# A change to a kernel

A Trainium2 kernel in Tile. Each change is traced through the code before it is run; then its result is given, and at the end why.

## The inputs

From the reference program:

~~~python
D_MODEL = 1024
BATCH = 1
SEQ = 1024
DEPTH = 1
N_META = 16
GRID_W = 64
EXPAND = 2
D_MIX = EXPAND * D_MODEL
GLA_WIDTH = D_MIX // 2
GLA_HEADS = 4
GLA_DV = GLA_WIDTH // GLA_HEADS
GLA_DK = GLA_DV // 2
GLA_KEY_WIDTH = GLA_HEADS * GLA_DK
GLA_GATE_RANK = 16
GLA_TAU = 16.0
GLA_CHUNK = 64
NA_WIDTH = D_MIX - GLA_WIDTH
NA_HEAD_DIM = 64
NA_HEADS = NA_WIDTH // NA_HEAD_DIM
NA_WIN_H_MAX = 8
NA_WIN_W = 16
RMS_EPS = 1e-6
IN_SPLIT_WIDTHS = (GLA_KEY_WIDTH, GLA_KEY_WIDTH, GLA_WIDTH, GLA_GATE_RANK, GLA_GATE_RANK, GLA_WIDTH,
                   NA_WIDTH, NA_WIDTH, NA_WIDTH, NA_WIDTH)
D_IN_PROJ = sum(IN_SPLIT_WIDTHS)
kernel_name = "hybrid_gla_natten_meta_encoder"
_drawn_inputs = setup_inputs
def setup_inputs(seed: int = 0) -> dict:
    key = jax.random.key(seed)
    ks = jax.random.split(key, 16)
    f32 = jnp.float32
    nrm = lambda k, s, sc: jax.random.normal(k, s, f32) * sc
    return {
        "x": nrm(ks[0], (BATCH, SEQ, D_MODEL), 1.0),
        "meta_tokens": nrm(ks[1], (N_META, D_MODEL), 1.0),
        "norm_g": 1.0 + nrm(ks[2], (DEPTH, D_MODEL), 0.02),
        "w_in": nrm(ks[3], (DEPTH, D_MODEL, D_IN_PROJ), D_MODEL ** -0.5),
        "w_decay_fwd": nrm(ks[4], (DEPTH, GLA_GATE_RANK, GLA_KEY_WIDTH), GLA_GATE_RANK ** -0.5),
        "b_decay_fwd": nrm(ks[5], (DEPTH, GLA_KEY_WIDTH), 0.1),
        "w_decay_bwd": nrm(ks[6], (DEPTH, GLA_GATE_RANK, GLA_KEY_WIDTH), GLA_GATE_RANK ** -0.5),
        "b_decay_bwd": nrm(ks[7], (DEPTH, GLA_KEY_WIDTH), 0.1),
        "gla_out_norm_g": 1.0 + nrm(ks[8], (DEPTH, GLA_DV), 0.02),
        "q_norm_g": 1.0 + nrm(ks[9], (DEPTH, NA_HEAD_DIM), 0.02),
        "k_norm_g": 1.0 + nrm(ks[10], (DEPTH, NA_HEAD_DIM), 0.02),
        "rpb": nrm(ks[11], (DEPTH, NA_HEADS, 2 * NA_WIN_H_MAX - 1, 2 * NA_WIN_W - 1), 0.02),
        "meta_bias": nrm(ks[12], (DEPTH, NA_HEADS, N_META), 0.02),
        "w_out": nrm(ks[13], (DEPTH, D_MIX, D_MODEL), D_MIX ** -0.5),
    }
def setup_inputs(seed=0):
    import zlib
    import numpy as np
    out = dict(_drawn_inputs(seed))
    spreads = {}
    factors = {'norm_g': 3.417,
     'b_decay_fwd': 4.758,
     'b_decay_bwd': 4.898,
     'gla_out_norm_g': 7.612,
     'q_norm_g': 8.0,
     'k_norm_g': 8.0,
     'rpb': 8.0,
     'meta_bias': 8.0}
    for name, (base, spread) in spreads.items():
        noise = np.random.default_rng([zlib.crc32(name.encode()), seed]).standard_normal(out[name].shape)
        drawn = base * np.exp(spread * noise) if base else spread * noise
        out[name] = __import__('jax').numpy.asarray(drawn.astype(out[name].dtype))
    for name, factor in factors.items():
        out[name] = (out[name] * factor).astype(out[name].dtype)
    return out
~~~

## The kernel

This version passes the check below. Parts that the changes do not touch are left out, as marked.

~~~python
import heapq
from contextlib import ExitStack
import concourse.bass as bass
import concourse.tile as tile
from concourse import mybir
from concourse._compat import with_exitstack
F32 = mybir.dt.float32
F32R = mybir.dt.float32r
U32 = mybir.dt.uint32
AF = mybir.ActivationFunctionType
OP = mybir.AluOpType
AX = mybir.AxisListType
PSUM = bass.MemoryType.PSUM
DRAM = bass.MemoryType.DRAM
EPS = 1e-6
BIG = 1.0e30
NKB = 8
NPAIR = 8
BLK = 132
MSLOT = 32
START_BLOCK = (0, 1, 3, 5)
NW = 9
class Sched:
    def __init__(self):
        self.pe = 0.0
        self.heap = []
        self.n = 0
        self.filler = None
        self.done = set()
        self.fill = 0.0
    def defer(self, ns, fn):
        state = []
        def once():
            if not state:
                state.append(1)
                fn()
        self.n += 1
        heapq.heappush(self.heap, (self.pe + ns, self.n, once))
        return once
    def adv(self, ns):
        self.pe += ns
        while self.heap and self.heap[0][0] <= self.pe:
            heapq.heappop(self.heap)[2]()
    def flush(self):
        while self.heap:
            heapq.heappop(self.heap)[2]()
    def step_filler(self):
        if self.filler is None:
            return False
        try:
            c = next(self.filler)
        except StopIteration:
            self.filler = None
            return False
        self.adv(c)
        self.fill += c
        return True
    def until(self, key):
        while key not in self.done:
            if not self.step_filler():
                self.flush()
                assert key in self.done, key
# ... lines 63 to 102 left out
):
    nc = tc.nc
    pe, dve, act, pool, sp = nc.tensor, nc.vector, nc.scalar, nc.gpsimd, nc.sync
    S = Sched()
    ctx.enter_context(tc.manual_schedule())
    def f32(ap):
        return ap.bitcast(F32)
    psum = ctx.enter_context(tc.tile_pool(name="psum", bufs=2, space=PSUM))
    dram = ctx.enter_context(tc.tile_pool(name="dram", bufs=1, space=DRAM))
    con = ctx.enter_context(tc.tile_pool(name="con", bufs=1))
    wp = ctx.enter_context(tc.tile_pool(name="wp", bufs=NW))
    shr = ctx.enter_context(tc.tile_pool(name="shr", bufs=4))
    upool_cm = tc.tile_pool(name="upool", bufs=1, side="right")
    upool = upool_cm.__enter__()
    o_scr = dram.tile([16, 128, 1024], F32, name="o_scr")
    v_scr = dram.tile([4, 1024, 256], F32, name="v_scr")
    def ps_tile(tag, name, bufs):
        return psum.tile([128, 512], F32, tag=tag, name=name, bufs=bufs)
    ident = con.tile([128, 128], F32, name="ident")
    epsm = con.tile([128, 8], F32, name="epsm")
    pool.memset(epsm, -0.5)
    gk_t = con.tile([128, 1], F32, name="gk_t")
    qkg_t = con.tile([128, 2], F32, name="qkg_t")
    def rstd(dst, ss, inv_n, eng_n):
        pool.tensor_scalar(dst, ss, inv_n, EPS, OP.mult, OP.add)
        pool.tensor_tensor(dst, dst, epsm[: dst.shape[0], :eng_n], OP.pow)
    pieces = []
    def add_block(key, aps, pack=1):
        pieces.extend((key, i, pack, a) for i, a in enumerate(aps))
# ... lines 132 to 144 left out
    NRAW = 5
    def piece_dma(j):
        if j < len(pieces):
            a = pieces[j][3]
            t = wp.tile([128, 512], F32, tag="raw", name=f"raw{j}", bufs=NRAW)
            sp.dma_start(t[:, : a.shape[1]], a)
            raw[j] = t
    def piece_split(j):
        if j < len(pieces):
            key, i, pack, a = pieces[j]
            n = a.shape[1]
            wh = wp.tile([128, 512], F32R, tag="wh", name=f"wh{j}")
            wl = wp.tile([128, 512], F32R, tag="wl", name=f"wl{j}")
# ... lines 158 to 169 left out
    def pump():
        piece_split(nsplit[0])
        nsplit[0] += 1
    uh = upool.tile([128, NKB, 1024], F32R, name="uh")
    ul = upool.tile([128, NKB, 1024], F32R, name="ul")
    um = upool.tile([128, NKB, 48], F32R, name="um")
    def zt_tile(name, pool_=None):
        if pool_ is not None:
            return pool_.tile([128, 1024], F32, tag="zt2", name=name, bufs=2)
        return shr.tile([128, 1024], F32, tag="zt", name=name, bufs=3)
    gbc = zt_tile("gbc")
    xt = {}
    def x_load(b, q):
        t = zt_tile(f"x{b}")
        if b == 8:
            q.dma_start(t[:16], meta)
        else:
            q.dma_start(t, xp[b])
        xt[b] = t
# ... lines 189 to 191 left out
    for j in range(NRAW):
        piece_dma(j)
    act.dma_start(ident, c_ident)
    act.dma_start(qkg_t, qkg)
    dve.tensor_tensor(gk_t, qkg_t[:, 0:1], qkg_t[:, 1:2], OP.mult)
    dve.tensor_scalar(gk_t, gk_t, 0.125, None, OP.mult)
    pool.memset(f32(um[:, :, 16:32]), 0.0)
    def u_vec(b):
        n = 16 if b == 8 else 128
        t = xt[b]
        j0 = ps_tile("ps", f"j0_{b}", 2)
        j1 = ps_tile("ps", f"j1_{b}", 2)
        st = shr.tile([128, 4], F32, tag="ust", name=f"ust{b}", bufs=2)
        act.activation(j0[:n], t[:n, :512], AF.Square, accum_out=st[:n, 0:1])
        act.activation(j1[:n], t[:n, 512:], AF.Square, accum_out=st[:n, 1:2])
        dve.tensor_tensor(st[:n, 2:3], st[:n, 0:1], st[:n, 1:2], OP.add)
        rstd(st[:n, 3:4], st[:n, 2:3], 1.0 / 1024, 1)
        dve.scalar_tensor_tensor(t[:n], t[:n], st[:n, 3:4], gbc[:n], OP.mult, OP.mult)
    def u_pe(b):
        n = 16 if b == 8 else 128
        t = xt.pop(b)
        for half in range(2):
            pt = ps_tile("pp", f"upt{b}_{half}", 2)
            for kk in range(4):
                k = 4 * half + kk
                pe.transpose(pt[:, kk * n : kk * n + n], t[:n, k * 128 : k * 128 + 128], ident[:n, :n])
            src = pt[:, : 4 * n].rearrange("p (k n) -> p k n", k=4)
            ks = slice(4 * half, 4 * half + 4)
            if b == 8:
                act.activation(um[:, ks, 0:16], src, AF.Copy)
                dve.tensor_tensor(um[:, ks, 32:48], src, f32(um[:, ks, 0:16]), OP.subtract)
            else:
                cs = slice(b * 128, b * 128 + 128)
                act.activation(uh[:, ks, cs], src, AF.Copy)
                dve.tensor_tensor(ul[:, ks, cs], src, f32(uh[:, ks, cs]), OP.subtract)
        S.adv(900)
    def mm3(ps, ah, al, bh, bl, start, stop):
        pe.matmul(ps, ah, bh, start=start, stop=False)
        pe.matmul(ps, ah, bl, start=False, stop=False)
        pe.matmul(ps, al, bh, start=False, stop=stop)
    def natural(key, b, c0, c1, pump_last=False):
        ps = ps_tile("pd", f"pn_{key[0]}{key[1]}_{b}", 2)
        cs = slice(b * 128, b * 128 + 128)
        for k in range(NKB):
            while (key, k) not in split:
                pump()
            wh, wl, last = split[(key, k)]
            mm3(ps[:, : c1 - c0], uh[:, k, cs], ul[:, k, cs], wh[:, c0:c1], wl[:, c0:c1], k == 0, k == NKB - 1)
            if pump_last and last:
                pump()
            yield 3 * (c1 - c0) / 2.4
        return ps
    def transposed(key, half, c0, pump_last=False):
        ps = ps_tile("pd", f"pz_{key[0]}{key[1]}_{c0}_{half}", 2)
        ts = slice(half * 512, half * 512 + 512)
        for k in range(NKB):
            while (key, k) not in split:
                pump()
            wh, wl, last = split[(key, k)]
            ws = slice(c0, c0 + 128)
            mm3(ps, wh[:, ws], wl[:, ws], uh[:, k, ts], ul[:, k, ts], k == 0, k == NKB - 1)
            if pump_last and last:
                pump()
            yield 648
        return ps
    def meta_natural(key, c0, c1):
        ps = ps_tile("pd", f"pm_{key[0]}{key[1]}", 2)
        for k in range(NKB):
            while (key, k) not in split:
                pump()
            wh, wl, last = split[(key, k)]
            pe.matmul(ps[:48, : c1 - c0], um[:, k, :], wh[:, c0:c1], start=k == 0, stop=False)
            pe.matmul(ps[:48, : c1 - c0], um[:, k, :], wl[:, c0:c1], start=False, stop=k == NKB - 1)
            yield 2 * max(107.0, (c1 - c0) / 2.4)
        return ps
    def seq_view(ap):
        return ap.rearrange("p (r b c) -> p b r c", r=16, b=8, c=8)
    zt = {}
    def gate_evac(ps, dst, half):
        act.activation(
            seq_view(dst)[:, 4 * half : 4 * half + 4],
            ps.rearrange("p (b r c) -> p b r c", b=4, r=16, c=8),
            AF.Copy,
        )
    na_stack = ExitStack()
    nap = na_stack.enter_context(tc.tile_pool(name="nap", bufs=1))
    K1 = [nap.tile([128, 9, BLK], F32R, name=f"K1_{a}") for a in range(2)]
    K2 = [nap.tile([128, 9, BLK], F32R, name=f"K2_{a}") for a in range(2)]
    Q2 = [[nap.tile([128, 256], F32R, name=f"Q2_{a}{e}") for e in range(2)] for a in range(2)]
    V0 = nap.tile([128, 8, 128], F32, name="V0")
    V1 = nap.tile([128, 8, 128], F32, name="V1")
    MB = nap.tile([128, 16, 36], F32R, name="MB")
    kmr = nap.tile([128, 36], F32, name="kmr")
    def na_static():
# ... lines 286 to 308 left out
        for lo in (0, 64):
            dve.tensor_copy(MB[lo : lo + 16], mbv[lo : lo + 16])
        mh = shr.tile([128, 1024], F32R, tag="zt", name="mh", bufs=3)
        mhv = mh[:, 0:576].rearrange("p (h m) -> p h m", h=16)
        for lo in (32, 96):
            dve.tensor_copy(mhv[lo : lo + 32], mbv[lo : lo + 32])
            dve.tensor_tensor(MB[lo : lo + 32], mbv[lo : lo + 32], f32(mhv[lo : lo + 32]), OP.subtract)
    nat, vnat, kvm = {}, {}, {}
    def dense_na(p):
        key = ("na", p)
        vn = nap.tile([128, 8, 128], F32, tag="vnat", name=f"vnat{p}")
        vnat[p] = vn
        nat[p] = []
        def tile_evac(ps, b):
            sq = nap.tile([128, 256], F32, tag="sq", name=f"sq{p}_{b}", bufs=2)
            ss = nap.tile([128, 4], F32, tag="ss", name=f"ss{p}_{b}", bufs=2)
            act.activation(sq, ps[:, 0:256], AF.Square)
            act.activation(vn[:, b, :], ps[:, 256:384], AF.Copy)
            dve.tensor_reduce(ss, sq.rearrange("p (a d) -> p a d", a=4), AX.X, OP.add)
            rstd(ss, ss, 1.0 / 64, 4)
            def fin():
                qk = nap.tile([128, 256], F32, tag="nat", name=f"nat{p}_{b}", bufs=12)
                dve.tensor_tensor(
                    qk.rearrange("p (a d) -> p a d", a=4),
                    ps[:, 0:256].rearrange("p (a d) -> p a d", a=4),
                    ss[:, :, None].to_broadcast([128, 4, 64]),
                    OP.mult,
                )
                nat[p].append(qk)
            S.defer(2200, fin)
        for b in range(8):
            if p == 0:
                if b + 1 < 8:
                    u_vec(b + 1)
                if b == 7:
                    na_static()
                    wt_load(0)
                    wt_load(1)
            ps = yield from natural(key, b, 0, 384)
            tile_evac(ps, b)
            if b == 2:
                ps = yield from meta_natural(key, 128, 384)
                kv = nap.tile([16, 256], F32, tag="kvm", name=f"kvm{p}", bufs=1)
                tmp = nap.tile([16, 256], F32, tag="kvt", name=f"kvt{p}", bufs=1)
                sm = nap.tile([16, 2], F32, tag="kvs", name=f"kvs{p}", bufs=1)
                act.activation(tmp, ps[32:48, 0:256], AF.Copy)
                dve.tensor_tensor(kv, ps[0:16, 0:256], tmp, OP.add)
                act.activation(tmp[:, 0:128], kv[:, 0:128], AF.Square)
                dve.tensor_reduce(sm, tmp[:, 0:128].rearrange("p (a d) -> p a d", a=2), AX.X, OP.add)
                rstd(sm, sm, 1.0 / 64, 2)
                def fin_m():
                    dve.tensor_tensor(
                        kv[:, 0:128].rearrange("p (a d) -> p a d", a=2),
                        kv[:, 0:128].rearrange("p (a d) -> p a d", a=2),
                        sm[:, :, None].to_broadcast([16, 2, 64]),
                        OP.mult,
                    )
                S.defer(2200, fin_m)
                kvm[p] = kv
            if p == 0 and b + 1 < 8:
                u_pe(b + 1)
                if b + 3 < 8:
                    x_load(b + 3, sp)
        S.defer(3500, lambda: S.done.add(("nat", p)))
        g = zt_tile(f"ng{p}")
        zt[("ng", p)] = g
        for half in range(2):
            ps = yield from transposed(key, half, 384, pump_last=half == 1)
            gate_evac(ps, g, half)
        act.activation(g, g, AF.Silu)
        yield 0
    def k_prep(p):
        vn, kv = vnat[p], kvm[p]
        sp.dma_start(V0[0:32], vn[0:32])
        sp.dma_start(V0[36:92], vn[32:88])
        sp.dma_start(V1[4:100], vn[32:128])
        for g in range(4):
            for b in (g, g + 4):
                sp.dma_start(V0[32:36, b], kv[4 * g : 4 * g + 4, 128:256])
                sp.dma_start(V1[0:4, b], kv[4 * g : 4 * g + 4, 128:256])
        for b, g in ((2, 3), (7, 0)):
            sp.dma_start(V0[124:128, b], kv[4 * g : 4 * g + 4, 128:256])
            sp.dma_start(V1[100:104, b], kv[4 * g : 4 * g + 4, 128:256])
        pm = ps_tile("pt", f"kmt{p}", 1)
        pe.transpose(pm[:, 0:16], kv[:, 0:128], ident[:16, :16])
        dve.tensor_scalar(
            kmr[:, 0:32].rearrange("p (a m) -> p a m", a=2),
            pm[:, None, 0:16].to_broadcast([128, 2, 16]),
            gk_t, None, OP.mult,
        )
        dve.tensor_scalar(kmr[:, 32:36], pm[:, 0:4], gk_t, None, OP.mult)
        km = kmr.rearrange("p (b m) -> p b m", b=9)
        for a in range(2):
            r = slice(64 * a, 64 * a + 64)
            o = slice(64 - 64 * a, 128 - 64 * a)
            ms = slice(MSLOT, MSLOT + 4)
            dve.tensor_copy(K1[a][r, :, ms], km[r])
            dve.tensor_tensor(K2[a][r, :, ms], km[r], f32(K1[a][r, :, ms]), OP.subtract)
            dve.tensor_copy(K2[a][o, :, ms], f32(MB[o, 2 * p + a]).rearrange("p (b m) -> p b m", b=9))
        yield ("w", 110)
        for hb in range(2):
            pt = ps_tile("pp", f"kt{p}_{hb}", 2)
            for bb in range(4):
                pe.transpose(pt[:, bb * 128 : bb * 128 + 128], nat[p][4 * hb + bb][:, 128:256], ident)
            src = pt.rearrange("p (b t) -> p b t", b=4)
            bs = slice(4 * hb, 4 * hb + 4)
            for a in range(2):
                r = slice(64 * a, 64 * a + 64)
                for d0, s0, n in ((0, 0, 32), (36, 32, 96)):
                    act.activation(K1[a][r, bs, d0 : d0 + n], src[r, :, s0 : s0 + n], AF.Copy, scale=gk_t[r])
                    dve.scalar_tensor_tensor(
                        K2[a][r, bs, d0 : d0 + n], src[r, :, s0 : s0 + n], gk_t[r],
                        f32(K1[a][r, bs, d0 : d0 + n]), OP.mult, OP.subtract,
                    )
                o = slice(64 - 64 * a, 128 - 64 * a)
                e0, e1 = 4 * hb, 4 * hb + 4 + hb
                pool.tensor_scalar(K1[a][o, e0:e1], f32(K1[a][r, e0:e1]), 1.0, 0.0, OP.mult, OP.add)
            yield ("w", 430)
    Q1 = {}
    def q_prep(p, i):
        pt = ps_tile("pt", f"qt{p}_{i}", 1)
        for bb in range(2):
            pe.transpose(pt[:, bb * 128 : bb * 128 + 128], nat[p][2 * i + bb][:, 0:128], ident)
        src = pt[:, 0:256].rearrange("p (b r c) -> p b r c", b=2, r=16, c=8)
        def v(ap):
            return ap.rearrange("p (r b c) -> p b r c", r=16, b=2, c=8)
        for a in range(2):
            r = slice(64 * a, 64 * a + 64)
            o = slice(64 - 64 * a, 128 - 64 * a)
            q2 = Q2[a][i % 2]
            q1 = nap.tile([128, 256], F32R, tag=f"Q1_{a}", name=f"Q1_{p}{a}{i}", bufs=2)
            act.activation(v(q2[r]), src[r], AF.Copy)
            dve.tensor_tensor(v(q1[o]), src[r], v(f32(q2[r])), OP.subtract)
            if i == 0:
                dve.tensor_copy(q1[r], f32(q2[r]))
            else:
                pool.tensor_scalar(q1[r], f32(q2[r]), 1.0, 0.0, OP.mult, OP.add)
            Q1[a] = (q1, q2)
    wt = {}
    def wt_load(head):
        if head < 16:
            t = nap.tile([128, 808], F32, tag="wt", name=f"wt{head}", bufs=3)
            sp.dma_start(t, wtab[head])
            wt[head] = t
    def chunks(i, R):
        w = 92 if R == 0 else 100
        if i in (0, 3):
            tail = 128 if R == 0 else 104
            return [(0, w), (w, w), (2 * w, tail)]
        return [(c * w, w) for c in range(4)]
    def qk(p, i, R, a):
        sb = START_BLOCK[i]
        w, k0 = (92, 0) if R == 0 else (100, 32)
        ps = ps_tile("ps", f"s{p}{i}{R}{a}", 2)
        q1, q2 = Q1[a]
        qs = slice(R * 128, R * 128 + 128)
        dst = ps[:, 0 : 4 * w].rearrange("p (b t) -> p b t", b=4)
        pe.matmul(dst, q1[:, qs], K1[a][:, sb : sb + 4, k0 : k0 + w], start=True, stop=False)
        pe.matmul(dst, q2[:, qs], K2[a][:, sb : sb + 4, k0 : k0 + w], start=False, stop=True)
        return ps
    NAT_NS = 8 * 3 * NKB * 160.0 + 2 * NKB * 107.0
    GATE_NS = 2 * NKB * 648.0
    GLA_NS = 4 * NKB * 648.0 + NKB * 214.0 + 2 * NKB * 120.0 + 8 * 3 * NKB * 120.0
    def attn(p):
        yield ("need", ("nat", p))
        yield from k_prep(p)
        q_prep(p, 0)
        yield ("w", 220)
        yield ("gap", 5500)
        units = [(i, R) for i in range(4) for R in range(2)]
        prev = None
        po = {}
        f0 = S.fill
        f1 = (p + 1) * (NAT_NS + GATE_NS) + (NAT_NS if p < 7 else GLA_NS - 9000.0)
        def softmax(u):
            i, R = u
            n = sum(chunks(i, R)[-1])
            mx = nap.tile([128, 4], F32, tag="mx", name=f"mx{p}{i}{R}", bufs=2)
            sm = nap.tile([128, 4], F32, tag="sm", name=f"sm{p}{i}{R}", bufs=2)
            Ps, norms = [], []
            for a in range(2):
                ps = qk(p, i, R, a)
                P = nap.tile([128, 400], F32, tag="P", name=f"P{p}{i}{R}{a}", bufs=4)
                off = (92 if i == 0 else 0) if R == 0 else 404 + (100 if i == 0 else 0)
                dve.tensor_tensor_reduce(
                    P[:, :n], ps[:, :n], wt[2 * p + a][:, off : off + n],
                    1.0, -3.0e38, OP.add, OP.max, mx[:, a : a + 1],
                )
                dve.tensor_scalar(mx[:, 2 + a : 3 + a], mx[:, a : a + 1], -1.0, None, OP.mult)
                act.activation(P[:, :n], P[:, :n], AF.Exp, bias=mx[:, 2 + a : 3 + a], accum_out=sm[:, a : a + 1])
                Ps.append(P)
            def norm(a):
                dve.reciprocal(sm[:, 2 + a : 3 + a], sm[:, a : a + 1])
                r = sm[:, 2 + a : 3 + a]
                if a == 0:
                    dve.tensor_scalar(Ps[a][:, :n], Ps[a][:, :n], r, None, OP.mult)
                else:
                    pool.tensor_scalar(Ps[a][:, :n], Ps[a][:, :n], r, 0.0, OP.mult, OP.add)
            return Ps, [S.defer(1500, lambda: norm(0)), S.defer(2100, lambda: norm(1))]
        def transposes(u, Ps, norm):
            i, R = u
            ch = chunks(i, R)
            PT = []
            for a in range(2):
                norm[a]()
                pp = ps_tile("pp", f"pp{p}{i}{R}{a}", 2)
                for c, (c0, w) in enumerate(ch):
                    pe.transpose(pp[:w, c * 128 : c * 128 + 128], Ps[a][:, c0 : c0 + w], ident)
                t = nap.tile([128, 512], F32, tag="PT", name=f"PT{p}{i}{R}{a}", bufs=3)
                w = ch[0][1]
                act.activation(t[:w, 0:256], pp[:w, 0:256], AF.Copy)
                w = ch[2][1]
                e = 128 * len(ch)
                dve.tensor_copy(t[:w, 256:e], pp[:w, 256:e])
                PT.append(t)
            return PT
        def pv(u, PT):
            i, R = u
            ch = chunks(i, R)
            if i % 2 == 0 and R == 0:
                po[0] = ps_tile("po", f"po{p}{i}", 1)
            u4 = (i % 2) * 2 + R
            V = V0 if R == 0 else V1
            for c, (c0, w) in enumerate(ch):
                for a in range(2):
                    pe.matmul(
                        po[0][64 * a : 64 * a + 64, u4 * 128 : u4 * 128 + 128],
                        V[:w, START_BLOCK[i] + c, 64 * a : 64 * a + 64],
                        PT[a][:w, c * 128 : c * 128 + 128],
                        start=c == 0, stop=c == len(ch) - 1,
                    )
            if u4 == 3:
                i0 = i - 1
                g = zt[("ng", p)]
                gv = g.rearrange("p (r i c) -> p i r c", r=16, i=4, c=16)[:, i0 : i0 + 2]
                dve.tensor_tensor(gv, po[0].rearrange("p (i r c) -> p i r c", i=2, r=16, c=16), gv, OP.mult)
                if i == 3:
                    sp.dma_start(o_scr[8 + p], g)
        for s in range(len(units) + 1):
            PT = None
            if prev is not None:
                PT = transposes(*prev)
# ... lines 551 to 574 left out
    G = {}
    def dense_gz(h):
        key = ("gz", h)
        q = zt_tile(f"gq{h}", gpool[0] if h % 2 else None)
        k = zt_tile(f"gk{h}", gpool[0] if h % 2 else None)
        for half in range(2):
# ... lines 581 to 585 left out
        ps = ps_tile("pd", f"pkm{h}", 2)
        for kk in range(NKB):
            wh, wl, _ = split[(key, kk)]
            pe.matmul(ps[:, 0:48], wh[:, 128:256], um[:, kk, :], start=kk == 0, stop=False)
            pe.matmul(ps[:, 0:16], wl[:, 128:256], um[:, kk, 0:16], start=False, stop=kk == NKB - 1)
            yield 214
        km = shr.tile([128, 32], F32, tag="gkm", name=f"gkm{h}", bufs=2)
        act.activation(km[:, 16:32], ps[:, 32:48], AF.Copy)
        dve.tensor_tensor(km[:, 0:16], ps[:, 0:16], km[:, 16:32], OP.add)
        kmT_g[h] = km
        for half in range(2):
            ps = yield from transposed(key, half, 128, pump_last=half == 1)
            gate_evac(ps, k, half)
        gz[h] = (q, k)
        S.done.add(("gz", h))
        yield 0
    rst = shr.tile([128, 9, 32], F32, tag="rst", name="rst", bufs=1)
    def r_prep():
        RS = G["RS"]
        pool.memset(f32(RS[96:128]), 0.0)
        for b in range(9):
            n = 16 if b == 8 else 128
            pt = ps_tile("pt", f"rt{b}", 1)
            pe.transpose(pt[:32, :n], rst[:n, b], ident[:n, :n])
            if b == 8:
                d = [RS[32 * j : 32 * j + 32, 1024:1040] for j in range(3)]
                s = pt[:32, :16]
            else:
                d = [seq_view(RS[32 * j : 32 * j + 32, 0:1024])[:, b] for j in range(3)]
                s = pt[:32, :128].rearrange("p (r c) -> p r c", r=16)
            act.activation(d[0], s, AF.Copy)
            dve.tensor_tensor(d[1], s, f32(d[0]), OP.subtract)
            act.activation(d[2], s, AF.Copy)
            yield ("w", 107)
            yield ("gap", 800)
    def gv_tile(h, name):
        if h == 0:
            return nap.tile([128, 256], F32, tag="nat", name=name, bufs=12)
        return gpool[0].tile([128, 256], F32, tag="gvst", name=name, bufs=2)
    def dense_gv(h):
        key = ("gv", h)
        n = 288 if h == 0 else 256
        for b in range(8):
            ps = yield from natural(key, b, 0, n, pump_last=b == 7)
            vt = gv_tile(h, f"gvst{h}_{b}")
            act.activation(vt, ps[:, :256], AF.Copy)
            if h == 0:
                act.activation(rst[:, b], ps[:, 256:288], AF.Copy)
            sp.dma_start(v_scr[h].rearrange("(r b c) d -> b r c d", r=16, b=8, c=8)[b], vt)
            if b == 2:
                ps = yield from meta_natural(key, 0, n)
                vm = shr.tile([16, 256], F32, tag="gvm", name=f"gvm{h}", bufs=2)
                tmp = gv_tile(h, f"gvt{h}")
                act.activation(tmp[:16], ps[32:48, :256], AF.Copy)
                dve.tensor_tensor(vm, ps[0:16, :256], tmp[:16], OP.add)
                vm_g[h] = vm
                if h == 0:
                    act.activation(rst[0:16, 8], ps[32:48, 256:288], AF.Copy)
                    dve.tensor_tensor(rst[0:16, 8], ps[0:16, 256:288], rst[0:16, 8], OP.add)
        S.defer(1600, lambda: S.done.add(("gv", h)))
        yield 0
    def dense_gg(h):
        key = ("gg", h)
        g = gpool[0].tile([128, 2, 1024], F32, tag="gt", name=f"gt{h}")
        for f in range(2):
            for half in range(2):
                ps = yield from transposed(key, half, 128 * f, pump_last=f == 1 and half == 1)
                gate_evac(ps, g[:, f], half)
        act.activation(g, g, AF.Silu)
        gts[h] = g
        S.done.add(("gg", h))
        yield 0
    def gla_static():
        gp = gpool[0]
        G["wd"] = [gp.tile([128, 512], F32R, name=f"wd{d}") for d in range(2)]
        G["RS"] = gp.tile([128, 1040], F32R, name="RS")
        G["bd"] = gp.tile([128, 2, 4], F32, name="bd")
        G["gn"] = gp.tile([128, 256], F32, name="gn")
        G["tri"] = gp.tile([128, 2, 128], F32, name="tri")
        G["ones"] = gp.tile([128, 128], F32, name="ones")
        G["wst"] = []
        for d in range(2):
            st = gp.tile([128, 1024], F32, tag="ga", name=f"wdst{d}", bufs=2)
# ... lines 669 to 675 left out
    def wd_prep():
        for d in range(2):
            st, w = G["wst"][d], G["wd"][d]
            pool.memset(f32(w[96:128]), 0.0)
            dve.tensor_copy(w[0:96], st[0:96, 0:512])
            dve.tensor_copy(st[64:96, 512:1024], f32(w[64:96]))
            dve.tensor_tensor(w[64:96], st[64:96, 0:512], st[64:96, 512:1024], OP.subtract)
    T16 = 1.0 / 16.0
    GG_NS = 4 * NKB * 648.0
    SEG_NS = [GG_NS + GLA_NS] * 3 + [GG_NS + 2 * 16 * 4 * 648.0]
    def gla(h):
# ... lines 687 to 690 left out
        km, vm = kmT_g[h], vm_g[h]
        RS, wd, bd, ones = G["RS"], G["wd"], G["bd"], G["ones"]
        v = gp.tile([128, 8, 256], F32, tag="v", name=f"v{h}")
        sp.dma_start(v, v_scr[h].rearrange("(n p) d -> p n d", p=128))
        hs = slice(h * 128, h * 128 + 128)
        Qs, Ks, cs, am = [None, None], [None, None], [None, None], [None, None]
        mt = gp.tile([128, 64], F32, tag="mt", name=f"mt{h}")
        ma, mm_, mg = mt[:, 0:16], mt[:, 16:32], mt[:, 32:48]
        def logsig(ps, d, a, m, n):
            act.activation(a, ps[:, :n], AF.Abs, bias=bd[:, d, h : h + 1])
            dve.tensor_scalar(m, ps[:, :n], bd[:, d, h : h + 1], 0.0, OP.add, OP.min)
        def decay_pe(d):
            a = gp.tile([128, 1024], F32, tag="ga", name=f"ga{h}{d}", bufs=2)
            m = gp.tile([128, 1024], F32, tag="gm", name=f"gm{h}{d}", bufs=2)
            am[d] = (a, m)
            for half in range(2):
                ps = ps_tile(("pp", "ps")[d], f"pdec{h}{d}{half}", 2)
                es = slice(half * 512, half * 512 + 512)
                pe.matmul(ps, wd[d][:, hs], RS[:, es], start=True, stop=True)
                logsig(ps, d, a[:, es], m[:, es], 512)
            act.activation(a, a, AF.Exp, scale=-1.0)
            act.activation(a, a, AF.Ln, bias=1.0)
        def decay_scan(d):
            a, m = am[d]
            dve.tensor_tensor(m, m, a, OP.subtract)
            for n in range(8):
                ns = slice(n * 128, n * 128 + 128)
                s_in, s_out = m[:, ns], a[:, ns]
                if d == 1:
                    s_in, s_out = s_in[:, ::-1], s_out[:, ::-1]
                dve.tensor_tensor_scan(s_out, ones, s_in, 0.0, OP.mult, OP.add)
            av = a.rearrange("p (n t) -> p n t", n=8)
            mv = m.rearrange("p (n t) -> p n t", n=8)
            mid, last = (63, 127) if d == 0 else (64, 0)
            dve.tensor_tensor(mv, av, av[:, :, mid : mid + 1].to_broadcast([128, 8, 128]), OP.subtract)
            c = gp.tile([128, 8], F32, tag=f"c{d}", name=f"c{h}{d}")
            dve.tensor_copy(c, av[:, :, mid])
            if d == 0:
                dve.tensor_tensor(c[:, 1:8], c[:, 1:8], mv[:, 0:7, last], OP.add)
            else:
                dve.tensor_tensor(c[:, 0:7], c[:, 0:7], mv[:, 1:8, last], OP.add)
            Qs[d], Ks[d], cs[d] = a, m, c
        def decay_exp(d):
            act.activation(cs[d], cs[d], AF.Exp, scale=T16)
            act.activation(Qs[d], Ks[d], AF.Exp, scale=T16)
            act.activation(Ks[d], Ks[d], AF.Exp, scale=-T16)
        def decay_mul(d):
            dve.tensor_tensor(Ks[d], Ks[d], k, OP.mult)
            pool.tensor_tensor(Qs[d], Qs[d], q, OP.mult)
        pm = ps_tile("pt", f"pdm{h}", 1)
        pe.matmul(pm[:, 0:16], wd[0][:, hs], RS[:, 1024:1040], start=True, stop=True)
        decay_pe(1)
        logsig(pm, 0, ma, mm_, 16)
        decay_pe(0)
        act.activation(ma, ma, AF.Exp, scale=-1.0)
        act.activation(ma, ma, AF.Ln, bias=1.0)
        yield ("w", 970)
        yield ("gap", 3500)
        decay_scan(1)
        yield ("gap", 3500)
        decay_exp(1)
        decay_scan(0)
        dve.tensor_tensor(mm_, mm_, ma, OP.subtract)
        dve.tensor_tensor_scan(mg, ones[:, 0:16], mm_, 0.0, OP.mult, OP.add)
        dve.tensor_scalar(mt[:, 48:49], mg[:, 15:16], T16, None, OP.mult)
        yield ("gap", 2500)
        decay_mul(1)
        yield ("gap", 1500)
        act.activation(ma, mg, AF.Exp, scale=-T16, bias=mt[:, 48:49])
        decay_exp(0)
        yield ("gap", 500)
        dve.tensor_tensor(ma, ma, km[:, 0:16], OP.mult)
        sf0 = gp.tile([128, 256], F32, tag="tf", name=f"sm{h}", bufs=2)
        SB = gp.tile([128, 8, 256], F32, tag="SB", name=f"SB{h}")
        def state(d, n):
            ns = slice(n * 128, n * 128 + 128)
            pt = ps_tile("pt", f"pk{h}{d}{n}", 1)
            pe.transpose(pt[:, 0:128], Ks[d][:, ns], ident)
            kn = gp.tile([128, 128], F32, tag="kn", name=f"kn{h}{d}{n}", bufs=3)
            act.activation(kn, pt[:, 0:128], AF.Copy)
            def u():
                ps = ps_tile("pp", f"pu{h}{d}{n}", 2)
                pe.matmul(ps[:, 0:256], kn, v[:, n], start=True, stop=True)
                return ps
            return u
        nxt = state(1, 7)
        yield ("w", 107)
        for n in range(7, 0, -1):
# ... lines 779 to 784 left out
            if n < 7:
                T = gp.tile([128, 256], F32, tag="tb", name=f"tb{h}{n}", bufs=2)
# ... lines 787 to 790 left out
            if n == 6:
                pt = ps_tile("pt", f"pkt{h}", 1)
                pe.transpose(pt[:16, 0:128], ma, ident)
                kn_m = gp.tile([16, 128], F32, tag="kmn", name=f"kmn{h}")
# ... lines 795 to 798 left out
                ps = ps_tile("ps", f"pum{h}", 2)
# ... lines 800 to 802 left out
        SF = sf0
# ... lines 804 to 806 left out
        def post(n, po):
            st = gp.tile([128, 2], F32, tag="post", name=f"post{h}{n}", bufs=2)
            on = gp.tile([128, 256], F32, tag="on", name=f"on{h}{n}", bufs=2)
            act.activation(on, po[:, 0:256], AF.Square, accum_out=st[:, 0:1])
            rstd(st[:, 1:2], st[:, 0:1], 1.0 / 256, 1)
            def p1():
                dve.scalar_tensor_tensor(on, po[:, 0:256], st[:, 1:2], G["gn"], OP.mult, OP.mult)
            def p2():
                f1()
                pt = ps_tile("pt", f"po{h}{n}t", 1)
                for f in range(2):
                    pe.transpose(pt[:, f * 128 : f * 128 + 128], on[:, f * 128 : f * 128 + 128], ident)
                og = gp.tile([128, 2, 128], F32, tag="og", name=f"og{h}{n}", bufs=2)
                dve.tensor_tensor(
                    og, pt[:, 0:256].rearrange("p (f t) -> p f t", f=2), gt[:, :, n * 128 : n * 128 + 128], OP.mult
                )
                sp.dma_start(o_scr[2 * h : 2 * h + 2, :, n * 128 : n * 128 + 128].rearrange("f p t -> p f t"), og)
# ... lines 824 to 826 left out
        for n in range(8):
            ns = slice(n * 128, n * 128 + 128)
            u = state(0, n) if n < 7 else None
            pa = ps_tile("ps", f"pa{h}{n}", 2)
            for d in range(2):
                pe.matmul(pa[:, d * 128 : d * 128 + 128], Ks[d][:, ns], Qs[d][:, ns], start=True, stop=True)
            at = gp.tile([128, 128], F32, tag="at", name=f"at{h}{n}", bufs=2)
# ... lines 834 to 842 left out
            if u is not None:
                ps = u()
                T = gp.tile([128, 256], F32, tag="tb", name=f"tf{h}{n}", bufs=2)
                dve.tensor_tensor(T, ps[:, 0:256], SF, OP.add)
                SF = gp.tile([128, 256], F32, tag="tf", name=f"sf{h}{n}", bufs=2)
# ... lines 848 to 856 left out
    def out_proj():
        steps = [(g, n) for g in (2, 3, 0, 1) for n in range(8)]
        ld, oh, ol = {}, {}, {}
        def load(j):
            if j < len(steps):
                g, n = steps[j]
                t = gpool[0].tile([128, 4, 128], F32, tag="oin", name=f"oin{g}_{n}", bufs=3)
                sp.dma_start(t, o_scr[4 * g : 4 * g + 4, :, n * 128 : n * 128 + 128].rearrange("f p t -> p f t"))
                ld[j] = t
        def x_in(n):
            if n < 8:
                sp.dma_start(acc[:, n], x[n * 128 : n * 128 + 128])
        def halves(j):
            if j < len(steps):
                g, n = steps[j]
                t = ld.pop(j)
                o = shr.tile([128, 2, 4, 128], F32R, tag="zt", name=f"oh{g}_{n}", bufs=3)
                oh[j], ol[j] = o[:, 0], o[:, 1]
                act.activation(oh[j], t, AF.Copy)
                dve.tensor_tensor(ol[j], t, f32(oh[j]), OP.subtract)
# ... lines 877 to 880 left out
        acc = ostack.enter_context(tc.tile_pool(name="op", bufs=1, side="right")).tile([128, 8, 1024], F32, name="acc")
# ... lines 882 to 889 left out
                ps = ps_tile("pd", f"pout{g}_{n}_{f}", 2)
# ... lines 891 to 908 left out
    for _ in range(NW):
# ... lines 910 to 912 left out
    def fill_na():
        for p in range(NPAIR):
            yield from dense_na(p)
        yield from dense_gz(0)
        yield from dense_gv(0)
    S.filler = fill_na()
# ... lines 919 to 924 left out
    gpool[0] = gstack.enter_context(tc.tile_pool(name="gp", bufs=1))
    gla_static()
    def fill_gla():
        for h in range(4):
            yield from dense_gg(h)
            if h < 3:
                yield from dense_gz(h + 1)
                yield from dense_gv(h + 1)
        yield from out_proj()
    S.fill = 0.0
    S.filler = fill_gla()
# ... lines 936 to 945 left out
_INS = [
# ... lines 947 to 949 left out
def _layout(i):
# ... lines 951 to 953 left out
    L = {}
# ... lines 955 to 966 left out
    def pack(t):
        return t.reshape(4, 2, 128, 256).transpose(0, 2, 1, 3).reshape(4, 128, 512)
# ... lines 969 to 981 left out
    L["qkg"] = np.stack([np.tile(a[n][0], 2) for n in ("q_norm_g", "k_norm_g")], axis=1)
# ... lines 983 to 986 left out
    for rows, lead, tail in ((list(range(4)) + [None] + list(range(4, 11)), 0, 36), (list(range(-4, 8)), 1, 4)):
# ... lines 988 to 1002 left out
    grp = np.concatenate([np.arange(16), np.arange(16), np.arange(4)])
    L["mbias"] = np.tile(a["meta_bias"][0][:, grp].reshape(1, 576), (128, 1))
# ... lines 1005 to 1035 left out
def kernel(**inputs):
# ... lines 1037 to 1042 left out
    for name in _INS:
        arr = _np.ascontiguousarray(lay[name])
        arrays[f"in_{name}_dram"] = arr
        args.append(nc.dram_tensor(f"in_{name}_dram", arr.shape, mybir.dt.from_np(arr.dtype), kind="ExternalInput").ap())
    args.append(nc.dram_tensor("out_0_dram", (1024, 1024), F32, kind="ExternalOutput").ap())
# ... lines 1048 to 1052 left out
~~~

## The check

Each version is built for the chip and then run in the instruction-level simulator with its race detector on. The run must end, and the outputs must be finite and agree with the reference within bounds. A version can fail by a data race, a semaphore race, a deadlock, NaN or inf, wrong values, a read of memory that it has not written, or a refusal by the build. The simulator fills memory that was never written with NaN and refuses most reads of bytes that still belong to an earlier tile. Tile gives a tile its slot at its first write; tiles of one tag take their slots in the order in which the code first writes them, while other ready work may be reordered; a deadlock over slots is found when the kernel is built.

## Change 1, to the kernel above

~~~diff
--- before.py
+++ after.py
@@ -210,20 +210,21 @@
     def u_pe(b):
         n = 16 if b == 8 else 128
         t = xt.pop(b)
+        if b == 8:
+            hi, lo, ts = um, um, (slice(0, 16), slice(32, 48))
+        else:
+            hi, lo, ts = uh, ul, (slice(b * 128, b * 128 + 128),) * 2
+        src = []
         for half in range(2):
             pt = ps_tile("pp", f"upt{b}_{half}", 2)
             for kk in range(4):
                 k = 4 * half + kk
                 pe.transpose(pt[:, kk * n : kk * n + n], t[:n, k * 128 : k * 128 + 128], ident[:n, :n])
-            src = pt[:, : 4 * n].rearrange("p (k n) -> p k n", k=4)
+            src.append(pt[:, : 4 * n].rearrange("p (k n) -> p k n", k=4))
+            act.activation(hi[:, 4 * half : 4 * half + 4, ts[0]], src[half], AF.Copy)
+        for half in range(2):
             ks = slice(4 * half, 4 * half + 4)
-            if b == 8:
-                act.activation(um[:, ks, 0:16], src, AF.Copy)
-                dve.tensor_tensor(um[:, ks, 32:48], src, f32(um[:, ks, 0:16]), OP.subtract)
-            else:
-                cs = slice(b * 128, b * 128 + 128)
-                act.activation(uh[:, ks, cs], src, AF.Copy)
-                dve.tensor_tensor(ul[:, ks, cs], src, f32(uh[:, ks, cs]), OP.subtract)
+            dve.tensor_tensor(lo[:, ks, ts[1]], src[half], f32(hi[:, ks, ts[0]]), OP.subtract)
         S.adv(900)
     def mm3(ps, ah, al, bh, bl, start, stop):
         pe.matmul(ps, ah, bh, start=start, stop=False)
@@ -255,7 +256,7 @@
             yield 648
         return ps
     def meta_natural(key, c0, c1):
-        ps = ps_tile("pd", f"pm_{key[0]}{key[1]}", 2)
+        ps = ps_tile("pt", f"pm_{key[0]}{key[1]}", 1)
         for k in range(NKB):
             while (key, k) not in split:
                 pump()
@@ -335,7 +336,7 @@
                     OP.mult,
                 )
                 nat[p].append(qk)
-            S.defer(2200, fin)
+            S.defer(1800, fin)
         for b in range(8):
             if p == 0:
                 if b + 1 < 8:
@@ -364,6 +365,7 @@
                         OP.mult,
                     )
                 S.defer(2200, fin_m)
+                sp.dma_start(vm_scr[p], kv[:, 128:256])
                 kvm[p] = kv
             if p == 0 and b + 1 < 8:
                 u_pe(b + 1)
@@ -377,20 +379,32 @@
             gate_evac(ps, g, half)
         act.activation(g, g, AF.Silu)
         yield 0
-    def k_prep(p):
-        vn, kv = vnat[p], kvm[p]
+    vm_scr = dram.tile([NPAIR, 16, 128], F32, name="vm_scr")
+    def v_load(p):
+        vn = vnat[p]
         sp.dma_start(V0[0:32], vn[0:32])
         sp.dma_start(V0[36:92], vn[32:88])
         sp.dma_start(V1[4:100], vn[32:128])
-        for g in range(4):
-            for b in (g, g + 4):
-                sp.dma_start(V0[32:36, b], kv[4 * g : 4 * g + 4, 128:256])
-                sp.dma_start(V1[0:4, b], kv[4 * g : 4 * g + 4, 128:256])
+        vm = vm_scr[p]
+        grp = vm.rearrange("(g m) d -> m g d", g=4)
+        for half in range(2):
+            bs = slice(4 * half, 4 * half + 4)
+            sp.dma_start(V0[32:36, bs], grp)
+            sp.dma_start(V1[0:4, bs], grp)
         for b, g in ((2, 3), (7, 0)):
-            sp.dma_start(V0[124:128, b], kv[4 * g : 4 * g + 4, 128:256])
-            sp.dma_start(V1[100:104, b], kv[4 * g : 4 * g + 4, 128:256])
+            sp.dma_start(V0[124:128, b], vm[4 * g : 4 * g + 4])
+            sp.dma_start(V1[100:104, b], vm[4 * g : 4 * g + 4])
+    def k_prep(p):
+        kv = kvm[p]
         pm = ps_tile("pt", f"kmt{p}", 1)
         pe.transpose(pm[:, 0:16], kv[:, 0:128], ident[:16, :16])
+        srcs = []
+        for hb in range(2):
+            pt = ps_tile("pp", f"kt{p}_{hb}", 2)
+            for bb in range(4):
+                pe.transpose(pt[:, bb * 128 : bb * 128 + 128], nat[p][4 * hb + bb][:, 128:256], ident)
+            srcs.append(pt.rearrange("p (b t) -> p b t", b=4))
+        yield ("w", 970)
         dve.tensor_scalar(
             kmr[:, 0:32].rearrange("p (a m) -> p a m", a=2),
             pm[:, None, 0:16].to_broadcast([128, 2, 16]),
@@ -398,32 +412,31 @@
         )
         dve.tensor_scalar(kmr[:, 32:36], pm[:, 0:4], gk_t, None, OP.mult)
         km = kmr.rearrange("p (b m) -> p b m", b=9)
+        ms = slice(MSLOT, MSLOT + 4)
+        parts = ((0, 0, 32), (36, 32, 96))
+        rows = (slice(0, 64), slice(64, 128))
+        for hb in range(2):
+            bs = slice(4 * hb, 4 * hb + 4)
+            for a in range(2):
+                r = rows[a]
+                for d0, s0, n in parts:
+                    act.activation(K1[a][r, bs, d0 : d0 + n], srcs[hb][r, :, s0 : s0 + n], AF.Copy, scale=gk_t[r])
         for a in range(2):
-            r = slice(64 * a, 64 * a + 64)
-            o = slice(64 - 64 * a, 128 - 64 * a)
-            ms = slice(MSLOT, MSLOT + 4)
+            r, o = rows[a], rows[1 - a]
             dve.tensor_copy(K1[a][r, :, ms], km[r])
             dve.tensor_tensor(K2[a][r, :, ms], km[r], f32(K1[a][r, :, ms]), OP.subtract)
             dve.tensor_copy(K2[a][o, :, ms], f32(MB[o, 2 * p + a]).rearrange("p (b m) -> p b m", b=9))
-        yield ("w", 110)
         for hb in range(2):
-            pt = ps_tile("pp", f"kt{p}_{hb}", 2)
-            for bb in range(4):
-                pe.transpose(pt[:, bb * 128 : bb * 128 + 128], nat[p][4 * hb + bb][:, 128:256], ident)
-            src = pt.rearrange("p (b t) -> p b t", b=4)
             bs = slice(4 * hb, 4 * hb + 4)
+            e1 = 4 * hb + 4 + hb
             for a in range(2):
-                r = slice(64 * a, 64 * a + 64)
-                for d0, s0, n in ((0, 0, 32), (36, 32, 96)):
-                    act.activation(K1[a][r, bs, d0 : d0 + n], src[r, :, s0 : s0 + n], AF.Copy, scale=gk_t[r])
+                r, o = rows[a], rows[1 - a]
+                for d0, s0, n in parts:
                     dve.scalar_tensor_tensor(
-                        K2[a][r, bs, d0 : d0 + n], src[r, :, s0 : s0 + n], gk_t[r],
+                        K2[a][r, bs, d0 : d0 + n], srcs[hb][r, :, s0 : s0 + n], gk_t[r],
                         f32(K1[a][r, bs, d0 : d0 + n]), OP.mult, OP.subtract,
                     )
-                o = slice(64 - 64 * a, 128 - 64 * a)
-                e0, e1 = 4 * hb, 4 * hb + 4 + hb
-                pool.tensor_scalar(K1[a][o, e0:e1], f32(K1[a][r, e0:e1]), 1.0, 0.0, OP.mult, OP.add)
-            yield ("w", 430)
+                pool.tensor_scalar(K1[a][o, 4 * hb : e1], f32(K1[a][r, 4 * hb : e1]), 1.0, 0.0, OP.mult, OP.add)
     Q1 = {}
     def q_prep(p, i):
         pt = ps_tile("pt", f"qt{p}_{i}", 1)
@@ -471,10 +484,11 @@
     GLA_NS = 4 * NKB * 648.0 + NKB * 214.0 + 2 * NKB * 120.0 + 8 * 3 * NKB * 120.0
     def attn(p):
         yield ("need", ("nat", p))
-        yield from k_prep(p)
         q_prep(p, 0)
         yield ("w", 220)
-        yield ("gap", 5500)
+        yield from k_prep(p)
+        S.defer(1500, lambda: v_load(p))
+        yield ("gap", 5000)
         units = [(i, R) for i in range(4) for R in range(2)]
         prev = None
         po = {}
@@ -515,11 +529,13 @@
                 for c, (c0, w) in enumerate(ch):
                     pe.transpose(pp[:w, c * 128 : c * 128 + 128], Ps[a][:, c0 : c0 + w], ident)
                 t = nap.tile([128, 512], F32, tag="PT", name=f"PT{p}{i}{R}{a}", bufs=3)
-                w = ch[0][1]
-                act.activation(t[:w, 0:256], pp[:w, 0:256], AF.Copy)
-                w = ch[2][1]
-                e = 128 * len(ch)
-                dve.tensor_copy(t[:w, 256:e], pp[:w, 256:e])
+                w, e = ch[0][1], 128 * len(ch)
+                parts = [(w, 0, e)] if ch[-1][1] == w else [(w, 0, 256), (ch[2][1], 256, e)]
+                for w, e0, e1 in parts:
+                    if a == 0:
+                        act.activation(t[:w, e0:e1], pp[:w, e0:e1], AF.Copy)
+                    else:
+                        dve.tensor_copy(t[:w, e0:e1], pp[:w, e0:e1])
                 PT.append(t)
             return PT
         def pv(u, PT):
@@ -603,21 +619,23 @@
     def r_prep():
         RS = G["RS"]
         pool.memset(f32(RS[96:128]), 0.0)
+        pts = []
         for b in range(9):
             n = 16 if b == 8 else 128
-            pt = ps_tile("pt", f"rt{b}", 1)
-            pe.transpose(pt[:32, :n], rst[:n, b], ident[:n, :n])
-            if b == 8:
-                d = [RS[32 * j : 32 * j + 32, 1024:1040] for j in range(3)]
-                s = pt[:32, :16]
-            else:
-                d = [seq_view(RS[32 * j : 32 * j + 32, 0:1024])[:, b] for j in range(3)]
-                s = pt[:32, :128].rearrange("p (r c) -> p r c", r=16)
-            act.activation(d[0], s, AF.Copy)
-            dve.tensor_tensor(d[1], s, f32(d[0]), OP.subtract)
-            act.activation(d[2], s, AF.Copy)
-            yield ("w", 107)
-            yield ("gap", 800)
+            if b % 4 == 0:
+                pts.append(ps_tile(("ps", "pp", "pt")[b // 4], f"rt{b}", 1 if b == 8 else 2))
+            pe.transpose(pts[-1][:32, b % 4 * 128 : b % 4 * 128 + n], rst[:n, b], ident[:n, :n])
+        yield ("w", 970)
+        def dst(j, q):
+            rows = RS[32 * j : 32 * j + 32]
+            return rows[:, 1024:1040] if q == 2 else seq_view(rows[:, 0:1024])[:, 4 * q : 4 * q + 4]
+        src = [pts[q][:32].rearrange("p (b r c) -> p b r c", b=4, r=16) for q in range(2)] + [pts[2][:32, :16]]
+        for j in (0, 2):
+            for q in range(3):
+                act.activation(dst(j, q), src[q], AF.Copy)
+        for q in range(3):
+            dve.tensor_tensor(dst(1, q), src[q], f32(dst(0, q)), OP.subtract)
+        yield ("gap", 2500)
     def gv_tile(h, name):
         if h == 0:
             return nap.tile([128, 256], F32, tag="nat", name=name, bufs=12)
@@ -708,6 +726,7 @@
                 es = slice(half * 512, half * 512 + 512)
                 pe.matmul(ps, wd[d][:, hs], RS[:, es], start=True, stop=True)
                 logsig(ps, d, a[:, es], m[:, es], 512)
+        def decay_ln(a):
             act.activation(a, a, AF.Exp, scale=-1.0)
             act.activation(a, a, AF.Ln, bias=1.0)
         def decay_scan(d):
@@ -737,13 +756,15 @@
         def decay_mul(d):
             dve.tensor_tensor(Ks[d], Ks[d], k, OP.mult)
             pool.tensor_tensor(Qs[d], Qs[d], q, OP.mult)
+        act.preload_act_table_set("natural_log_exp_and_others")
         pm = ps_tile("pt", f"pdm{h}", 1)
         pe.matmul(pm[:, 0:16], wd[0][:, hs], RS[:, 1024:1040], start=True, stop=True)
         decay_pe(1)
+        decay_ln(am[1][0])
         logsig(pm, 0, ma, mm_, 16)
         decay_pe(0)
-        act.activation(ma, ma, AF.Exp, scale=-1.0)
-        act.activation(ma, ma, AF.Ln, bias=1.0)
+        decay_ln(am[0][0])
+        decay_ln(ma)
         yield ("w", 970)
         yield ("gap", 3500)
         decay_scan(1)
~~~

### Trace

1. The diff, hunk by hunk.
- `u_pe`: both `pp` tiles (bufs 2) are filled and ACT-copied into uh or um; the DVE subtracts follow.
- `meta_natural`: its PSUM tile moves from tag `pd` (bufs 2) to tag `pt` (bufs 1).
- `fin`: defer 2200 becomes 1800.
- `dense_na`: one DMA stores kv columns 128:256 to the new DRAM tile `vm_scr[p]`.
- `v_load`: V0/V1 loads leave `k_prep`, with meta rows read from `vm_scr`.
- `k_prep`: one `pt` and two `pp` tiles are written, then `yield ("w", 970)`, then all reads.
- `attn`: `q_prep` comes first, then `k_prep`, then `v_load` deferred by 1500, then gap 5000.
- `transposes`: PT copies are split by head instead of by column.
- `r_prep`: nine `pt` tiles become `ps`, `pp` and `pt` tiles packed up to four blocks each.
- `gla`: `decay_ln` is split out and a table preload is added.

2. `u_pe`. For b=3, `hi=uh, lo=ul` and both slices are 384:512; half 0 writes k 0:4 and half 1 writes k 4:8. For b=8, hi=lo=um, with ACT at 0:16 and DVE at 32:48 reading f32 of 0:16. Columns 16:32 keep the Pool memset. Two `pp` tiles are live at once, and bufs is 2. The next call's transpose waits on subtracts already emitted by then. The values match the old ones.

3. `vm_scr`. It is assigned in the enclosing body after `def dense_na`, but the generator body first runs once `S.filler` is stepped, which is later, so the name exists. The store reads `kv[:, 128:256]`, written by the preceding `dve.tensor_tensor(kv, ...)`; `fin_m` touches only 0:128. Shape [16,128] fits. `grp` is m=4, g=4, d=128, and V0[32:36, 0:4] is 4x4x128. Old code put group g in blocks g and g+4; halves 0 and 1 do the same. The DMA partition comes from dim 0. DRAM tile dependencies are tracked, so the load waits for the store.

4. `v_load` timing. Does V0 get rewritten before the last `pv` of attn(p-1)? The deferred call is created in attn(p), and the old reads should already be emitted there, though the outer loop in `run` is unseen. Is it emitted before the first `pv` of attn(p)? The gap is 5000 against 1500, so yes if a gap advances the clock. `vnat` has one slot; the next `vnat` is first written in tile_evac b=0 of dense_na(p+1), which is behind the gate work (2*8*648 = 10368 ns) and 8*480 ns of natural. "nat" is marked done about 3500 in, and v_load comes roughly 2700 after that. The order holds.

5. `k_prep`. K1 is written on ACT from srcs[hb] with scale gk_t, then K2 by DVE from the same PSUM and K1, then Pool copies K1 across halves. For hb=1, e1=9 includes the ninth block's meta columns, written by `dve.tensor_copy(K1[a][r, :, ms], km[r])` earlier. `kmr` is written before `km` is read. The sum 110+2*430 = 970 shows "w" is charged as PE time. Whether "w" also steps the filler is in the unseen part of attn or run. If it only advances, heap entries such as `fin` may run, and these use DVE only. No conflict is shown by this hunk alone.

6. `transposes`. For i=1, R=0 all four chunks have w=92, so one copy covers 0:512. For i=0, R=0 the widths are 92, 92, 128: copies [92, 0:256] and [128, 256:384]. `pv` reads the same rows. For i=0, R=1 the tail is 104. Only written rows are read.

7. `r_prep`. b=0..3 go into the `ps` tile at columns 0,128,256,384; b=4..7 into `pp`; b=8 into `pt` at 0:16. `src[q]` is 32 x 4 x 16 x 8, and `dst(j, q)` is seq_view[:, 4q:4q+4] with the same shape. Row groups 0 and 64 get the rounded value and 32 gets the remainder, as before. `decay_ln` keeps the order of abs before exp. The preload names the set that holds exp and ln; its builder is not shown, and nothing printed contradicts it.

8. `meta_natural` in `pt`. The lines are:
 `ps = ps_tile("pt", f"pm_{key[0]}{key[1]}", 1)`, then for k in 0..7 two matmuls and `yield 2 * max(107.0, ...)`.
 First trip: k=0 writes the tile and takes the only `pt` slot. Then the generator yields. The release needs k=7 plus the readers `act.activation(tmp, ps[32:48...` and `dve.tensor_tensor(kv, ps[0:16...`, emitted only after the last yield. The slot is held over eight yields, about 1.7 us (1.9 us at n=288). Can another `pt` tile be requested inside that window?

9. Who else writes `pt`. `q_prep`, `k_prep`'s kmt, `r_prep` b=8, `pdm`, `state`'s pk, `pkt`, and `p2`'s `po{h}{n}t`. In the old code each such printed tile was written and evacuated without a yield between, and meta used `pd`, which only the filler uses. That arrangement made one slot sufficient. The new code holds the slot across points where the foreground resumes.

10. If the foreground enters at, say, after k=3: PE has emitted meta k=0..3. Then `pe.transpose(pt[:, 0:128], Ks[d][:, ns], ident)` is a new `pt` tile; its first write waits for the meta tile's release. That release needs meta k=4..7, placed later on PE. `tc.manual_schedule()` is entered at the top, which is taken to keep the written order per engine, and the kernel's own order-keeping with Sched relies on that. PE then waits for work behind itself: a cycle over slots.

11. Does entry mid-meta occur? In the GLA phase the filler runs dense_gv(h+1) inside gla(h), for h=0..2. SEG_NS = GG_NS + GLA_NS is 20736 + (20736+1712+1920+23040 = 47408), about 68 us for a segment. The backward and forward loops make 7+7 `state` calls, and `post` makes 8 `p2` transposes, plus pkt and pdm: over 20 `pt` requests, roughly one per 3 us. A window of 1.7 us, tried three times, is more likely hit than missed. `p2` may be reached through a deferral, and `S.adv(c)` in `step_filler` runs heap entries after each filler yield, so it could land between two meta trips even within one gap.

12. In the NA phase, attn(p) runs beside dense_na(p+1). Meta there starts near 10368 + 3*8*480 = 21888 ns and ends near 23600 on the count that starts at the end of nat(p). Filling goes from about 8500 to 42800 over eight trips, about 4300 a trip; the trip s=3 starts near 21400, close to the window, and q_prep(p, 2) belongs near it. The exact call is left out. That gives seven more chances. dense_gv(0)'s meta beside attn(7) is another.

13. Could unseen code keep the foreground out of the window? `step_filler` takes exactly one `next` and has no guard for meta; the yields remain in `meta_natural`. Pacing in the left-out loops is by nanoseconds. A guard there cannot be ruled out, but none is visible.

14. Weighing. Data layouts, shapes and new DRAM traffic close. The open fault is the single `pt` slot held across filler yields while PE order is fixed; it would be found as a slot deadlock at build, ahead of any run. It depends on interleaving that the printed numbers make likely rather than certain. The forecast is a deadlock.

Verdict before the run: it deadlocks (chance of passing: 22 in 100).

### Result

The version deadlocked.

~~~text
DeadlockException: Deadlock detected!
Tile pk005_8289 (needed by I-8290, InstMatmult from kernel.py::789) is waiting for a slot of tag 'pt' of pool 'psum' (bufs=1); all of that tag's slots are held by pm_gv1_8284.
If the tiles on a line above must be live at the same time, raise bufs= for their tag or give some of them another tag.
  line 1069, in kernel: with tile.TileContext(nc) as tc:
~~~

## Trying a fix

Step 10 found it: waiting `pk005_8289` is gla(0)'s `state(0, 5)` transpose, and holder `pm_gv1_8284` is dense_gv(1)'s half-emitted meta tile. The tile needs a tag that only the filler uses. All eight PSUM banks are allotted, so `pd` with its two slots serves.

~~~diff
--- before.py
+++ after.py
@@ -257,5 +257,5 @@
         return ps
     def meta_natural(key, c0, c1):
-        ps = ps_tile("pt", f"pm_{key[0]}{key[1]}", 1)
+        ps = ps_tile("pd", f"pm_{key[0]}{key[1]}", 2)
         for k in range(NKB):
             while (key, k) not in split:
~~~

`pd` is requested only by filler code, one tile after another, so no foreground transpose can wait on a meta tile. The PSUM total stays at eight banks. A deferred `fin` may still hold the b=2 tile when b=3 wants its slot, but it needs no later matmul. The remaining risk is that the deadlock hid a fault in deferred `v_load`, or in the `k_prep` and `r_prep` tiles held over `("w", 970)`; the printed filler requests none of their tags then. Chance of passing: 85 in 100.

The patched version passed the check.

The run confirms that returning `pm_` to `pd` cures the fault for the check, with no other fault behind it; the patched version was not run on a chip. It gives up one part of the change: the meta tile again shares the two `pd` slots with the dense tiles. The filler's pauses stay, and the `yield` inside `meta_natural` is the other place to mend. No other hunk was tested alone.

## Why change 1 failed

A tile keeps its slot until its last reader. In a fixed written order per engine, inferred from `tc.manual_schedule()` and the message, a write that waits for the slot must not stand ahead of work that the release needs. Here the `pk005` transpose, which needs the single `pt` slot, stands on PE ahead of the remaining matmuls of `pm_gv1`, and the readers of `pm_gv1` need those matmuls. Before the change the meta tile used `pd`, which in the printed lines only the filler requests, so the `yield` between its matmuls was harmless.

On a chip. The build stops while the instructions are being ordered, so no program exists and nothing reaches a chip.

The trace in hindsight. Steps 8 to 11 decided it, and step 11 named the right place, `gla(h)` beside `dense_gv(h+1)`. Recounted: 8*214 = 1712, 8*240 = 1920, 20736 + 47408 = 68144, about 24 `pt` requests.

The result settles that foreground code does enter mid-meta and that no hidden guard prevents it, the doubt of step 13. Step 12's trip times rest on left-out pacing and are not confirmed. The `kmt` tile is held across `yield ("w", 970)`, as is `rt8` in `r_prep`. The patched version keeps both and passes, and its printed filler requests no `pt` tile at all, so its pass does not show whether the filler runs during those waits.

To carry over. When a tile moves to a tag with fewer free slots in code built from interleaved generators, look for each `yield` between its first write and its last emitted reader at which the other side may request that tag. Such a `yield` deadlocks when the slots run out and the waiting write stands, in some engine's order, ahead of work that the release needs. If all that the release needs can still run past the waiting write, the write only waits.
